# A change to a kernel

A Trainium2 kernel in raw Bass. Each change is traced through the code before it is run; then its result is given, and at the end why.

## The inputs

From the reference program:

~~~python
D_MODEL = 1024
BATCH = 1
SEQ = 512
DEPTH = 2
NSA_HEADS = 8
NSA_GROUPS = 2
NSA_HPG = NSA_HEADS // NSA_GROUPS
NSA_DK = 64
NSA_DV = 64
CMP_BLOCK = 32
CMP_STRIDE = 16
SLC_BLOCK = 64
N_SELECT = 16
WINDOW = 512
MLA_HEADS = 8
MLA_NOPE = 64
MLA_ROPE = 32
MLA_V = 64
MLA_Q_RANK = 384
MLA_KV_RANK = 256
ROPE_THETA = 10000.0
D_FF = 2816
N_MOD = 9
Q_BLOCK = 128
NORM_EPS = 1e-6
IN_SPLITS = (
    NSA_HEADS * NSA_DK,
    NSA_GROUPS * NSA_DK,
    NSA_GROUPS * NSA_DV,
    NSA_GROUPS * NSA_DK,
    NSA_GROUPS * NSA_DV,
    NSA_GROUPS * NSA_DK,
    NSA_GROUPS * NSA_DV,
    3 * NSA_HEADS,
    MLA_Q_RANK,
    MLA_KV_RANK,
    MLA_ROPE,
    2 * D_MODEL,
)
IN_TOTAL = sum(IN_SPLITS)
DEPTH_2 = 1
N_BRANCH = 4
BRANCH_WIDTH = 512
ML_HEADS = 4
ML_DK = 128
ML_DV = 128
FX_HEADS = 4
FX_DH = 128
LRU_WIDTH = 512
LRU_BLOCKS = 8
LRU_BLOCK = 64
CONV_WIDTH = 4
LRU_C = 8.0
GLA_HEADS = 4
GLA_DK = 64
GLA_DV = 128
GLA_RANK = 16
GLA_TAU = 16.0
D_FF_2 = 4 * D_MODEL
CHUNK = 64
def setup_inputs(seed=0):
    out = dict(first_inputs(seed))
    for name, value in second_inputs(seed + 1).items():
        if name != "x":
            out[name + "_2"] = value
    return out
def setup_inputs(seed=0):
    import zlib
    import numpy as np
    out = dict(_drawn_inputs(seed))
    spreads = {}
    factors = {'mla_q_norm': 8.0, 'mla_kv_norm': 3.878, 'fx_qnorm_g_2': 2.933, 'fx_knorm_g_2': 2.751}
    for name, (base, spread) in spreads.items():
        noise = np.random.default_rng([zlib.crc32(name.encode()), seed]).standard_normal(out[name].shape)
        drawn = base * np.exp(spread * noise) if base else spread * noise
        out[name] = __import__('jax').numpy.asarray(drawn.astype(out[name].dtype))
    for name, factor in factors.items():
        out[name] = (out[name] * factor).astype(out[name].dtype)
    return out
~~~

## The kernel

This version passes the check below. Parts that the changes do not touch are left out, as marked.

~~~python
S = 512
DM = 1024
FF1 = 22
FF2 = 32
NRAW = 5
NW = 3
AHEAD = 2
CHUNK_FF = 11
def chunks(n, step):
    return [(a, min(step, n - a)) for a in range(0, n, step)]
def plan():
    t, side = [], []
    def fm(name, nk, c):
        for k0, n in chunks(nk, 8):
            t.append((name, k0, n, c * 128, 128, True))
            if side:
                t.append(side.pop(0))
    def pair(n0, c0, n1, c1):
        t.append((n0, 0, 8, c0 * 128, 128, True))
        t.append((n1, 0, 8, c1 * 128, 128, True))
    def ffn(g, u, d, nf):
        for a, n in chunks(nf, CHUNK_FF):
# ... lines 23 to 39 left out
    def ada(l, groups):
        side.extend((f"ada{l}", 8 * g + k, 1, 0, 1024, False) for g in groups for k in range(8))
# ... lines 42 to 77 left out
    def tokens(name):
        for k0 in range(0, 8, 2):
            t.append((name, k0, 2, 0, 512, True))
    def gates(n):
        for m in range(8):
            fm("zg", 8, 8 * n + m)
    def merge(n):
        for m in range(8):
            fm(f"br{n}", 4, m)
# ... lines 87 to 112 left out
def columns():
    at, n = {}, 0
    for name, w in ([(f"{x}{l}", w) for l in range(2) for x, w in
                       (("bada", 72), ("qn", 3), ("kvn", 2), ("pek", 32), ("pev", 32))]
                    + [("fin", 8), ("n1", 8), ("n2", 8), ("bml", 13), ("bfx", 8), ("blru", 8), ("bgla", 8), ("bg", 32),
                       ("mlg", 4), ("fq", 1), ("fk", 1), ("cw", 16), ("cb", 4), ("lba", 4), ("lbx", 4), ("lam", 4),
                       ("gba", 2), ("glg", 4), ("half", 32),
                       ("ident", 128), ("ones", 128), ("sel", 512)]):
        at[name] = (n, w)
        n += w
    return at, n
def program(nc, A, OUT, stop=None):
# ... lines 125 to 128 left out
    ALU, ACT, AX = mybir.AluOpType, mybir.ActivationFunctionType, mybir.AxisListType
    MUL, ADD, SUB, MAX, MIN = ALU.mult, ALU.add, ALU.subtract, ALU.max, ALU.min
    V, SC, PO, TE = nc.vector, nc.scalar, nc.gpsimd, nc.tensor
    top = ExitStack()
    names = [0]
    def sem(name):
        return top.enter_context(nc.semaphore(name))
    class Queue:
        def __init__(self, name):
            self.sem, self.n, self.ops, self.seen = sem("s_" + name), 0, [], {}
        def __call__(self, waits, f, *args, inc=True, **named):
            need = {}
            for s, v in waits:
                if self.seen.get(s.name, 0) < v:
                    need[s.name] = (s, max(v, need.get(s.name, (s, 0))[1]))
            for k, (s, v) in need.items():
                self.seen[k] = v
            self.n += inc
            self.ops.append((list(need.values()), f, args, named, inc))
            return (self.sem, self.n)
        def last(self):
            return (self.sem, self.n)
        def run(self, eng):
            for waits, f, args, named, inc in self.ops:
                for s, v in waits:
                    eng.wait_ge(s, v)
                if f is not None:
                    i = f(*args, **named)
                    if inc:
                        i.then_inc(self.sem, 1)
        def dma(self, waits, s, dst, src):
            self(waits, lambda: nc.sync.dma_start(dst, src).then_inc(s, 16), inc=False)
    pe, act, dve, pool, sp = (Queue(x) for x in ("pe", "act", "dve", "pool", "sp"))
    def barrier():
        toks = [q.last() for q in (pe, act, dve, pool)]
        for q in (pe, act, dve, pool):
            q([t for t in toks if t[0] is not q.sem], None, inc=False)
    def sb(ctx, shape, dt=F32):
        names[0] += 1
        return ctx.enter_context(nc.sbuf_tensor(f"t{names[0]}", shape, dt))
    class Slot:
        def __init__(self, ap):
            self.ap, self.free, self.held = ap, [], False
        def done(self, *toks):
            self.free, self.held = list(toks), False
    class Ring:
        def __init__(self, slots):
            self.slots, self.i = slots, 0
        def take(self):
            s = self.slots[self.i % len(self.slots)]
            assert not s.held, "a buffer is taken before its release"
            self.i += 1
            s.held = True
            return s
        def next_held(self):
            return self.slots[self.i % len(self.slots)].held
    banks = [Slot(top.enter_context(nc.psum_tensor(f"ps{i}", [128, 512], F32))) for i in range(8)]
    B8 = Ring(banks)
# ... lines 187 to 189 left out
    raw = [sb(top, [128, 1024]) for _ in range(NRAW)]
# ... lines 191 to 195 left out
    tmp = Ring([Slot(sb(top, [128, 512])) for _ in range(4)])
    mod = sb(top, [128, 144])
    small = sb(top, [128, 96])
    def col(name, i=0, n=1):
        a, w = cols[name]
        assert i + n <= w
        return cst[:, a + i:a + i + n]
# ... lines 203 to 208 left out
    ntab = [0]
    def table(dst, src, *waits):
        sp.dma(waits, s_tab, dst, src)
        ntab[0] += 1
        return (s_tab, 16 * ntab[0])
# ... lines 214 to 217 left out
    IN = (s_in, 32)
# ... lines 219 to 222 left out
        def __init__(self):
            self.off, self.dma_n, self.split_n, self.next, self.released = 0, 0, 0, 0, set()
            self.rawfree = [[] for _ in range(NRAW)]
            self.wslots = Ring([Slot(i) for i in range(NW)])
            self.tiles = {}
        def load(self):
            i = self.dma_n
            name, k0, nk, c0, w, split = todo[i]
            n, s, off = nk * w, i % NRAW, self.off
            src = A["w"][off:off + 128 * n].rearrange("(p n) -> p n", p=128)
            sp.dma(self.rawfree[s], s_raw[s], raw[s][:, 0:n], src)
            self.off += 128 * n
            self.dma_n += 1
            t = Tile()
            t.i, t.n, t.w, t.raw, t.s = i, n, w, raw[s], s
            t.landed = (s_raw[s], 16 * (i // NRAW + 1))
            self.tiles[i] = t
        def release_raw(self, t, *toks):
            self.rawfree[t.s] = list(toks)
            self.released.add(t.i)
            while self.dma_n < len(todo) and self.dma_n - NRAW in self.released:
                self.load()
        def split(self):
            t = self.tiles[self.split_n]
            if todo[t.i][5]:
                w = self.wslots.take()
                t.slot, n = w, t.n
                h, lo = wh[w.ap], wl[w.ap]
                a = act([t.landed, *w.free], SC.activation, h[:, 0:n], t.raw[:, 0:n], ACT.Copy)
                t.tok = dve([a, t.landed, *w.free], V.tensor_tensor, lo[:, 0:n], t.raw[:, 0:n], h[:, 0:n].bitcast(F32), SUB)
                self.release_raw(t, t.tok)
            self.split_n += 1
        def get(self, name, k0, c0):
            i = self.next
            assert todo[i][0] == name and todo[i][1] == k0 and todo[i][3] == c0, (todo[i], name, k0, c0)
            self.next += 1
            while self.split_n <= i + AHEAD and self.split_n < self.dma_n:
                if self.split_n > i and todo[self.split_n][5] and self.wslots.next_held():
                    break
                self.split()
            t = self.tiles.pop(i)
            if todo[i][5]:
                w = t.w
                t.hi = lambda k: wh[t.slot.ap][:, k * w:(k + 1) * w]
                t.lo = lambda k: wl[t.slot.ap][:, k * w:(k + 1) * w]
            return t
        def done(self, t, tok):
            if todo[t.i][5]:
                t.slot.done(tok)
            else:
                self.release_raw(t, tok)
    st = Stream()
    for _ in range(NRAW):
        st.load()
    sp.dma([], s_in, x[:], A["x"].rearrange("(k p) s -> p k s", p=128))
    def mm(out, lhsT, rhs, start, stop, *waits, inc=False):
        return pe([*waits], TE.matmul, out, lhsT, rhs, start=start, stop=stop, inc=inc)
    class HL:
        def __init__(self, h, lo, n):
            self.h, self.l, self.tok = h, lo, [None] * n
    U = HL(uh, ul, 8)
    side = []
    def split_to(dst, k, src, *waits):
        a = act([*waits], SC.activation, dst.h[:, k, :], src, ACT.Copy)
        dst.tok[k] = dve([a, *waits], V.tensor_tensor, dst.l[:, k, :], src, dst.h[:, k, :].bitcast(F32), SUB)
        return dst.tok[k]
    def fm(bank, name, k0, nk, c, R, first=True, last=True, r0=None):
        r0 = k0 if r0 is None else r0
        k = 0
        for a, n in chunks(nk, 8):
            t = st.get(name, k0 + a, c * 128)
            for i in range(n):
                r = r0 + a + i
                s0, s1 = first and k == 0, last and k == nk - 1
                waits = [t.tok, R.tok[r]] + (bank.free if s0 else [])
                mm(bank.ap[:, :], t.hi(i), R.h[:, r, :], s0, False, *waits)
                mm(bank.ap[:, :], t.lo(i), R.h[:, r, :], False, False)
                tok = mm(bank.ap[:, :], t.hi(i), R.l[:, r, :], False, s1, inc=(i == n - 1))
                k += 1
            st.done(t, tok)
            if side:
                side.pop(0)()
        return tok
    def fm_steps(bank, name, c, R):
        t = st.get(name, 0, c * 128)
        for k in range(8):
            mm(bank.ap[:, :], t.hi(k), R.h[:, k, :], k == 0, False, t.tok, R.tok[k], *(bank.free if k == 0 else []))
            mm(bank.ap[:, :], t.lo(k), R.h[:, k, :], False, False)
            tok = mm(bank.ap[:, :], t.hi(k), R.l[:, k, :], False, k == 7, inc=(k == 7))
            if k == 7:
                st.done(t, tok)
            if k % 2:
                yield tok
    def fm_pair(b0, n0, c0, b1, n1, c1, R):
        ts = [st.get(n0, 0, c0 * 128), st.get(n1, 0, c1 * 128)]
        toks = [None, None]
        for k in range(8):
            for j, b in enumerate((b0, b1)):
                t = ts[j]
                mm(b.ap[:, :], t.hi(k), R.h[:, k, :], k == 0, False, t.tok, R.tok[k], *(b.free if k == 0 else []))
                mm(b.ap[:, :], t.lo(k), R.h[:, k, :], False, False)
                toks[j] = mm(b.ap[:, :], t.hi(k), R.l[:, k, :], False, k == 7, inc=(k == 7))
        for t, tok in zip(ts, toks):
            st.done(t, tok)
        return toks
# ... lines 328 to 343 left out
    def sumsq(ap, first, tok):
        if first:
            return pool([tok, *acc.free], PO.tensor_tensor, acc.ap[:], ap, ap, MUL)
        t = tmp.take()
        a = pool([tok, *t.free], PO.tensor_tensor, t.ap[:], ap, ap, MUL)
        b = pool([a], PO.tensor_tensor, acc.ap[:], acc.ap[:], t.ap[:], ADD)
        t.done(b)
        return b
# ... lines 352 to 367 left out
    def rstd_row(i, tok):
        dg = tmp.take()
        for b in range(4):
            a = dve([tok, *dg.free], V.tensor_scalar, dg.ap[:, 128 * b:128 * b + 128], ident, small[:, 32 + 4 * i + b:33 + 4 * i + b], None, MUL)
        bk = B8.take()
        bk.tok = mm(bk.ap[:, :], ones, dg.ap[:], True, True, a, *bk.free, inc=True)
        dg.done(bk.tok)
        return bk
    def apply(src, n, r, dst, scale, shift=None):
        free = pe.last()
        rest = []
# ... lines 379 to 391 left out
        return dst.tok[n - 1]
    def norm(src, n, parts, div, dst, scale, shift=None):
        t, used = rstd_cols([parts], [div], 1e-6)
        acc.done(used)
        for s in tail:
            s.done(used)
        tail.clear()
        return apply(src, n, rstd_row(0, t), dst, scale, shift)
# ... lines 400 to 402 left out
        def add(g, k):
            o = 72 * l + 8 * g
            t = st.get(f"ada{l}", 8 * g + k, 0)
            tok = dve([t.landed, tc], V.tensor_tensor_reduce, t.raw[:], t.raw[:], crow[:], 1.0, 0.0, MUL, ADD, mod[:, o + k:o + k + 1])
            st.done(t, tok)
            if k < 7:
                return
            tok = dve([tok, IN], V.tensor_tensor, mod[:, o:o + 8], mod[:, o:o + 8], col(f"bada{l}", 8 * g, 8), ADD)
            if g % 3 == 1:
                tok = dve([tok], V.tensor_scalar, mod[:, o:o + 8], mod[:, o:o + 8], 1.0, None, ADD)
            if g in (2, 8):
                tok = dve([tok], V.tensor_scalar, mod[:, o:o + 8], mod[:, o:o + 8], 0.5, None, MUL)
        return [lambda g=g, k=k: add(g, k) for g in groups for k in range(8)]
    def update(bank, tok, m, gate, sq, more=None):
# ... lines 417 to 444 left out
    def ffn(g, u, d, nf, gate, sq, extra=None, more=None):
        with ExitStack() as c:
# ... lines 447 to 449 left out
            H = HL(sb(c, [128, CHUNK_FF, 512], F32R), sb(c, [128, CHUNK_FF, 512], F32R), CHUNK_FF)
# ... lines 451 to 490 left out
    def attend(units, c, pt=None, spare=None, p=()):
        SB_, TB_, OB_ = Ring(banks[0:3]), Ring(banks[3:5] if spare else banks[3:6]), Ring(banks[5:7] if spare else banks[6:8])
        P = Ring([Slot(a) for a in p] + [Slot(sb(c, [128, 512])) for _ in range(4 - len(p))])
        PT = Ring([Slot(a) for a in pt or [sb(c, [128, 512]) for _ in range(3)]])
# ... lines 495 to 497 left out
        def s0(u):
            bk = SB_.take()
            L = u["L"]
            u["bk"], u["tq"] = bk, mm(bk.ap[:, 0:L], u["q"], u["k"], True, True, *u["waits"], *bk.free, inc=True)
        def s0b(u):
            bk, L, t = u["bk"], u["L"], u["tq"]
            bias, tb, slot = u["bias"]()
            p, s = P.take(), st4.take()
            u["p"], u["s"] = p, s
            a = dve([t, tb, *p.free, *s.free], V.tensor_tensor_reduce, p.ap[:, 0:L], bk.ap[:, 0:L], bias, 1.0, 3.0e38, ADD, MIN, s.ap[:, 0:1])
            bk.done(a)
            if slot is not None:
                slot.done(a)
            u["te"] = act([a], SC.activation, p.ap[:, 0:L], p.ap[:, 0:L], ACT.Exp, bias=s.ap[:, 0:1], scale=-1.0, accum_out=s.ap[:, 1:2])
# ... lines 512 to 558 left out
    SLOPE = [2.0 ** -(h + 1) for h in range(8)]
    def mla_nsa(l, oA, oB, toA, toB, c):
        with ExitStack() as c1:
# ... lines 562 to 625 left out
            with ExitStack() as c2:
                ckv, rope = oB[:, 0:2, :], oB[:, 2:4, :]
                cq, acc2 = mq[:, 4:7, :], mk[:, 7, :]
                Q = HL(sb(c2, [128, 3, 512], F32R), sb(c2, [128, 3, 512], F32R), 3)
                C = HL(sb(c2, [128, 2, 512], F32R), sb(c2, [128, 2, 512], F32R), 2)
# ... lines 631 to 713 left out
                def turn(dst, bank, t, j):
                    t0, t1 = tmp.take(), tmp.take()
                    a = dve([t, trope, *t0.free], V.tensor_tensor, t0.ap[64:96, :], bank.ap[64:96, :], rope[64:96, j, :], MUL)
                    b = dve([t, trope, *t1.free], V.tensor_tensor, t1.ap[64:96, :], bank.ap[96:128, :], rope[96:128, j, :], MUL)
                    o = pool([a, b, free], PO.tensor_tensor, dst, t0.ap[64:96, :], t1.ap[64:96, :], ADD)
                    t0.done(o)
                    t1.done(o)
                    return b, o
# ... lines 722 to 749 left out
            with ExitStack() as c2:
# ... lines 751 to 754 left out
                state = {}
                def bias_of(h, i, first, last):
                    def f():
                        if first:
                            s = bh.take()
                            state[h] = (s, dve([td, *s.free], V.tensor_scalar, s.ap[:], dist[:], -SLOPE[h], None, MUL))
                        s, t = state[h]
                        return s.ap[:, 384 - 128 * i:512], t, s if last else None
                    return f
                def close(o, tok, j):
                    def f(bk, t):
                        tok[j] = act([t], SC.activation, o[:, j, :], bk[:], ACT.Copy)
                        return tok[j]
                    return f
                for hh in range(4):
                    for i in range(4):
                        for br in range(2):
                            for g in range(2):
                                h = 4 * g + hh
                                units.append(dict(
                                    L=128 * i + 128, q=q[:, hh, 128 * i:128 * i + 128],
# ... lines 776 to 783 left out
                for j in range(4):
                    for i in range(4):
                        for h in (2 * j, 2 * j + 1):
                            p0 = 64 * (h % 2)
                            units.append(dict(
                                L=128 * i + 128, q=mq[0:96, h, 128 * i:128 * i + 128], k=mk[0:96, h, 0:128 * i + 128],
                                waits=[*tmq, *tmk, tmv], bias=lambda i=i: (mask[:, 384 - 128 * i:512], tmask, None), gate=None,
                                open=h % 2 == 0 and i == 0, first=True, end=True, pre=None,
                                out=lambda bk, p0=p0, i=i: bk[p0:p0 + 64, 128 * i:128 * i + 128],
# ... lines 793 to 796 left out
    def mix(l, gate):
        with ExitStack() as c:
# ... lines 799 to 801 left out
            OA = HL(sb(c, [128, 4, 512], F32R), sb(c, [128, 4, 512], F32R), 4)
            OB = HL(sb(c, [128, 4, 512], F32R), sb(c, [128, 4, 512], F32R), 4)
# ... lines 804 to 807 left out
            Y = HL(Yh, Yl, 8)
            for m in range(8):
# ... lines 810 to 824 left out
                s1.done(a)
                s0.done(split_to(Y, m, s0.ap[:], a))
            for m in range(8):
                b = B8.take()
                tok = fm(b, f"wo{l}", 0, 8, m, Y)
                tok = update(b, tok, m, gate, True)
            barrier()
        return tok
    def tokens(c, name, i):
        v = sb(c, [128, 4, 512])
        bt = tmp.take()
        tb = table(bt.ap[:], A["btok"][:, 512 * i:512 * i + 512], *bt.free)
        bs = tm(name, 8, 512, U, 2)
        for b in range(4):
            a = dve([bs[b].tok, tb], V.tensor_tensor, v[:, b, :], bs[b].ap[:], bt.ap[:], ADD)
            bs[b].done(a)
        bt.done(a)
        return v, a
    def feature(dst, name, i, bias, func=ACT.Identity, scale=1.0):
        b = B8.take()
        t = fm(b, name, 0, 8, i, U)
        a = act([t], SC.activation, dst, b.ap[:], func, bias=bias, scale=scale)
        b.done(a)
        return a
    def log_sigmoid(c, src, tok):
        t = sb(c, [128, 512])
        a = act([tok], SC.activation, t[:], src, ACT.Abs)
        a = act([a], SC.activation, t[:], t[:], ACT.Exp, scale=-1.0)
        a = act([a], SC.activation, t[:], t[:], ACT.Ln, bias=1.0)
        return dve([a, tok], V.scalar_tensor_tensor, t[:], src, 0.0, t[:], MIN, SUB), t
    class Gates:
        def __init__(self, n, sg, bgh, free):
            self.n, self.sg, self.bgh, self.free = n, sg, bgh, list(free)
            self.tok, self.m, self.tile, self.later = [None] * 8, 0, None, []
        def step(self, bank):
            if self.tile is None:
# ... lines 861 to 871 left out
        def settle(self):
            for i, b, t in self.later:
                a = act([t, *self.free], SC.activation, self.sg[:, i, :], b.ap[:], ACT.Tanh,
                        bias=self.bgh[:, 8 * self.n + i:8 * self.n + i + 1], scale=0.5)
                b.done(a)
                self.tok[i] = dve([a], V.tensor_scalar, self.sg[:, i, :], self.sg[:, i, :], 0.5, 0.5, MUL, ADD)
            self.later.clear()
        def __call__(self, n=1):
            for _ in range(n):
                self.settle()
                if self.m < 8:
                    self.step(lambda: banks[7])
        def run(self, n):
            for _ in range(n):
                if self.m < 8:
                    self.step(lambda: B8.take() if banks[7].held else banks[7])
        def flush(self):
            self.settle()
            while self.m < 8:
                self.run(4)
                self.settle()
    def merge(n, Y, merged, sg, g, tm_, out=None):
        g.flush()
        gone = pe.last()
        for m in range(8):
            b = B8.take()
            t = fm(b, f"br{n}", 0, 4, m, Y)
            if n == 0:
                a = dve([t, g.tok[m]], V.tensor_tensor, merged[:, m, :], sg[:, m, :], b.ap[:], MUL)
                b.done(a)
            else:
                a = dve([t, g.tok[m]], V.tensor_tensor, sg[:, m, :], sg[:, m, :], b.ap[:], MUL)
                b.done(a)
                a = dve([a, tm_[m]], V.tensor_tensor, merged[:, m, :], merged[:, m, :], sg[:, m, :], ADD)
            tm_[m] = a
            if out is not None:
                split_to(out, m, merged[:, m, :], a, gone)
    def head_norm(hs, toks, sq, gain, gate, Y, fill):
        ts = [pool([toks[h]], PO.tensor_tensor, sq[:, h, :], hs[:, h, :], hs[:, h, :], MUL) for h in range(4)]
        free = pe.last()
        fill.settle()
        fill.run(6)
        t, _ = rstd_cols([[(sq[:, h, :], ts[h])] for h in range(4)], [128], 1e-6)
        fill.run(2)
        rows = [rstd_row(h, t) for h in range(4)]
        fill.settle()
        fill.run(8)
        rest = []
        for h in range(5):
            if h < 4:
                r = rows[h]
                a = dve([r.tok], V.tensor_tensor, hs[:, h, :], hs[:, h, :], r.ap[:], MUL)
                r.done(a)
                a = dve([a], V.scalar_tensor_tensor, hs[:, h, :], hs[:, h, :], gain(h), gate[:, h, :], MUL, MUL)
                rest.append(act([a, free], SC.activation, Y.h[:, h, :], hs[:, h, :], ACT.Copy))
            if h > 0:
                Y.tok[h - 1] = dve([rest[h - 1], free], V.tensor_tensor, Y.l[:, h - 1, :], hs[:, h - 1, :], Y.h[:, h - 1, :].bitcast(F32), SUB)
    def second():
        B8.slots = banks[0:7]
        with ExitStack() as c:
            merged = sb(c, [128, 8, 512])
            Y = HL(sb(c, [128, 4, 512], F32R), sb(c, [128, 4, 512], F32R), 4)
            sg = sb(c, [128, 8, 512])
            tmg = [None] * 8
            bgh = sb(c, [128, 32])
            ffx = sb(c, [128, 512])
            rows = sb(c, [128, 512])
            nrm = dve([IN], V.tensor_scalar, bgh[:], col("bg", 0, 32), 0.5, None, MUL)
            act([nrm], None, inc=False)
            with ExitStack() as d:
                qk = sb(d, [128, 8, 512])
                mo = sb(d, [128, 4, 512])
                ai = sb(d, [4, 512])
# ... lines 945 to 949 left out
                for i in range(2):
                    b = (b0, b1)[i]
                    tqk = act([t01[i]], SC.activation, qk[:, i, :], b.ap[:], ACT.Identity, bias=col("bml", i))
                    b.done(tqk)
                for i in range(2, 8):
                    tqk = feature(qk[:, i, :], "zml", i, col("bml", i))
                b = B8.take()
                t = fm(b, "zml", 0, 8, 8, U)
                tr = act([t], SC.activation, rows[:], b.ap[:], ACT.Identity, bias=col("bml", 8))
                ti = act([t], SC.activation, ai[:], b.ap[64:68, :], ACT.Identity, bias=cst[64:68, cols["bml"][0] + 8:cols["bml"][0] + 9])
                b.done(ti)
                with ExitStack() as e:
                    tl, lf = log_sigmoid(e, rows[:], tr)
                    tF = dve([tl], V.tensor_tensor_scan, ffx[:], lf[:], lf[:], 0.0, ADD, ALU.bypass)
                for i in range(4):
                    bk = B8.take()
                    t = fm(bk, "zml", 0, 8, 9 + i, U)
                    a = dve([t], V.tensor_scalar, mo[:, i, :], bk.ap[:], col("bml", 9 + i), None, ADD)
                    bk.done(a)
                    a = act([a], SC.activation, mo[:, i, :], mo[:, i, :], ACT.Tanh, scale=0.5)
                    tmo = dve([a], V.tensor_scalar, mo[:, i, :], mo[:, i, :], 0.5, 0.5, MUL, ADD)
                v, tv = tokens(d, "zmlT", 0)
                fill = Gates(0, sg, bgh, [])
                a = dve([tF, ti], V.tensor_tensor, ai[:], ai[:], ffx[0:4, :], SUB)
                tm_ = dve([a], V.tensor_tensor_scan, mx[:], ai[:], ai[:], 0.0, MAX, MAX)
                tf = dve([tm_], V.tensor_tensor, fmx[:], mx[:], ffx[0:4, :], ADD)
                b = B8.take()
                for j in range(4):
                    t = pe([a, *b.free], TE.transpose, b.ap[:, 4 * j:4 * j + 4], ai[:, 128 * j:128 * j + 128], ident[0:4, 0:4])
                tac = dve([t], V.tensor_copy, acol[:].rearrange("p j h -> p (j h)"), b.ap[:, 0:16])
                b.done(tac)
                hs, hv = qk[:, 0:4, :], [None] * 4
                E = Ring([Slot(sb(d, [128, 512])) for _ in range(4)])
                for h in range(4):
# ... lines 984 to 986 left out
                    teb = mm(eb.ap[:], sel, fmx[:], True, True, tf, *eb.free, inc=True)
                    d0, d1 = tmp.take(), tmp.take()
                    te = act([teb, *d0.free], SC.activation, d0.ap[:], eb.ap[:], ACT.Exp, scale=-1.0)
                    eb.done(te)
# ... lines 991 to 1023 left out
            with ExitStack() as d:
# ... lines 1025 to 1064 left out
                for h in range(4):
                    for i in range(4):
                        def bias(h=h, i=i):
                            s, L = bh.take(), 128 * i + 128
                            a = dve([tfb, tfc, *s.free], V.tensor_scalar, s.ap[:, 0:L], fb[:, h, 0:L], fcol[:, i, h:h + 1], None, SUB)
                            a = dve([a, tmk], V.tensor_tensor, s.ap[:, L - 128:L], s.ap[:, L - 128:L], mask[:, 384:512], ADD)
                            return s.ap[:, 0:L], a, s
                        def close(bk, t, h=h):
                            return split_to(Y, h, bk[:], t, pe.last())
                        units.append(dict(
                            L=128 * i + 128, q=qk[:, h, 128 * i:128 * i + 128], k=qk[:, 4 + h, 0:128 * i + 128],
                            waits=[tqk, tv], bias=bias, gate=None, open=i == 0, first=True, end=True, pre=None,
                            out=lambda bk, i=i: bk[:, 128 * i:128 * i + 128],
                            v=lambda b, h=h: v[:, b, 128 * h:128 * h + 128], close=close if i == 3 else None))
                attend(units, d, [sq[:, 5 + i, :] for i in range(3)], fill, [ffx])
                ms.done(dve.last())
                fill.flush()
                barrier()
            merge(1, Y, merged, sg, fill, tmg)
            with ExitStack() as d:
                bd = sb(d, [128, 1024])
                t = st.get("lru", 0, 0)
                tbd = act([t.landed], SC.activation, bd[:], t.raw[:], ACT.Copy)
                st.done(t, tbd)
                sp8 = sb(d, [128, 4])
                s1 = sb(d, [128, 4])
                a = act([IN], SC.activation, s1[:], col("lam", 0, 4), ACT.Abs)
                a = act([a], SC.activation, s1[:], s1[:], ACT.Exp, scale=-1.0)
                a = act([a], SC.activation, s1[:], s1[:], ACT.Ln, bias=1.0)
                b_ = dve([IN], V.tensor_scalar, sp8[:], col("lam", 0, 4), -1.0, 0.0, MUL, MAX)
                a = dve([a, b_], V.tensor_tensor, sp8[:], sp8[:], s1[:], ADD)
                tsp = dve([a], V.tensor_scalar, sp8[:], sp8[:], -8.0, None, MUL)
                hb = sb(d, [128, 12])
                a = dve([IN], V.tensor_scalar, hb[:, 0:4], col("lba", 0, 4), 0.5, None, MUL)
                thb = dve([IN], V.tensor_scalar, hb[:, 4:8], col("lbx", 0, 4), 0.5, None, MUL)
                xc = sb(d, [128, 4, 512])
                xb = sb(d, [128, 2, 512])
                tx = [None] * 4
                for i in range(4):
                    a = feature(xb[:, i % 2, :], "zlru", i, col("blru", i)) if i < 2 else None
                    if a is None:
                        b = B8.take()
                        t = fm(b, "zlru", 0, 8, i, U)
                        a = act([t, tx[i - 2]], SC.activation, xb[:, i % 2, :], b.ap[:], ACT.Identity, bias=col("blru", i))
                        b.done(a)
                    src = xb[:, i % 2, :]
                    a = dve([a], V.tensor_scalar, xc[:, i, :], src, col("cw", 12 + i), col("cb", i), MUL, ADD)
                    for j in range(3):
                        n = 512 - (3 - j)
                        a = dve([a], V.scalar_tensor_tensor, xc[:, i, 3 - j:512], src[:, 0:n], col("cw", 4 * j + i), xc[:, i, 3 - j:512], MUL, ADD)
                    tx[i] = a
                gy = sb(d, [128, 4, 512])
                for i in range(4):
                    tgy = feature(gy[:, i, :], "zlru", 4 + i, col("blru", 4 + i), ACT.Gelu_apprx_tanh)
                fill = Gates(2, sg, bgh, tmg)
                R, I, T = sb(d, [128, 2, 512]), sb(d, [128, 2, 512]), sb(d, [128, 2, 512])
                for i in range(4):
                    j = i % 2
                    prev = dve.last()
                    ga, gx = B8.take(), B8.take()
                    t = mm(ga.ap[:], bd[:, 128 * i:128 * i + 128], xc[:, i, :], True, True, tbd, tx[i], *ga.free, inc=True)
                    a = act([t, thb, prev], SC.activation, R[:, j, :], ga.ap[:], ACT.Tanh, bias=hb[:, i:i + 1], scale=0.5)
                    ga.done(a)
                    t = mm(gx.ap[:], bd[:, 512 + 128 * i:640 + 128 * i], xc[:, i, :], True, True, *gx.free, inc=True)
                    a2 = act([t, thb, prev], SC.activation, I[:, j, :], gx.ap[:], ACT.Tanh, bias=hb[:, 4 + i:5 + i], scale=0.5)
                    gx.done(a2)
                    fill()
                    a = dve([a], V.tensor_scalar, R[:, j, :], R[:, j, :], 0.5, 0.5, MUL, ADD)
                    a = dve([a, tsp], V.tensor_scalar, R[:, j, :], R[:, j, :], sp8[:, i:i + 1], None, MUL)
                    a2 = dve([a2], V.tensor_scalar, I[:, j, :], I[:, j, :], 0.5, 0.5, MUL, ADD)
                    a2 = dve([a2], V.tensor_tensor, I[:, j, :], I[:, j, :], xc[:, i, :], MUL)
                    e1 = act([a], SC.activation, T[:, j, :], R[:, j, :], ACT.Tanh, scale=-1.0)
                    e2 = act([a], SC.activation, R[:, j, :], R[:, j, :], ACT.Exp)
                    s = tmp.take()
                    a = dve([e2, *s.free], V.tensor_tensor, s.ap[:], R[:, j, :], R[:, j, :], MUL)
                    a = dve([a, e1], V.scalar_tensor_tensor, T[:, j, :], s.ap[:], 1.0, T[:, j, :], ADD, MUL)
                    s.done(a)
                    a = act([a], SC.activation, T[:, j, :], T[:, j, :], ACT.Sqrt)
                    a = dve([a, a2], V.tensor_tensor, T[:, j, :], T[:, j, :], I[:, j, :], MUL)
                    a = dve([a], V.tensor_tensor_scan, xc[:, i, :], R[:, j, :], T[:, j, :], 0.0, MUL, ADD)
                    a = dve([a, tgy], V.tensor_tensor, xc[:, i, :], xc[:, i, :], gy[:, i, :], MUL)
                    fill()
                    split_to(Y, i, xc[:, i, :], a, tgy)
                barrier()
            merge(2, Y, merged, sg, fill, tmg)
            with ExitStack() as d:
                qk = sb(d, [128, 4, 512])
                gg = sb(d, [128, 4, 512])
                hs = sb(d, [128, 4, 512])
                bc, kd = hs[:, 0:2, :], hs[:, 2:4, :]
                t = st.get("gwa", 0, 0)
                with ExitStack() as e:
                    for i in range(2):
                        b = B8.take()
                        tok = mm(b.ap[:], t.raw[96:112, 128 * i:128 * i + 128], rows[96:112, :], True, True, t.landed, tr, *b.free, inc=True)
                        la = sb(e, [128, 512])
                        a = act([tok], SC.activation, la[:], b.ap[:], ACT.Identity, bias=col("gba", i))
                        b.done(a)
                        a, lt = log_sigmoid(e, la[:], a)
                        a = dve([a], V.tensor_scalar, lt[:], lt[:], 1.0 / 16.0, None, MUL)
                        m = sb(e, [128, 512])
                        z = dve([], V.memset, m[:], 1.0)
                        z = dve([z], V.memset, m[:].rearrange("p (n s) -> p n s", s=64)[:, :, 0:1], 0.0)
                        tbc = dve([a, z], V.tensor_tensor_scan, bc[:, i, :], m[:], lt[:], 0.0, MUL, ADD)
                    st.done(t, tok)
                    barrier()
                for i in range(4):
                    tqk = feature(qk[:, i, :], "zgla", i, col("bgla", i))
                dec = sb(d, [128, 2, 8])
                E1 = sb(d, [128, 2, 512])
                for i in range(2):
                    last = bc[:, i, :].rearrange("p (n s) -> p n s", s=64)[:, :, 63:64]
                    tdec = act([tbc], SC.activation, dec[:, i, :].unsqueeze(2), last, ACT.Exp)
                    a = dve([tbc], V.tensor_tensor, kd[:, i, :].rearrange("p (n s) -> p n s", s=64), last.broadcast_to([128, 8, 64]),
                            bc[:, i, :].rearrange("p (n s) -> p n s", s=64), SUB)
                    a = act([a], SC.activation, kd[:, i, :], kd[:, i, :], ACT.Exp)
                    a0 = act([tbc], SC.activation, E1[:, i, :], bc[:, i, :], ACT.Exp)
                    tq = dve([a0, tqk], V.scalar_tensor_tensor, qk[:, i, :], qk[:, i, :], 0.125, E1[:, i, :], MUL, MUL)
                    tkd = dve([a, tqk], V.tensor_tensor, kd[:, i, :], kd[:, i, :], qk[:, 2 + i, :], MUL)
                    a = act([tq], SC.activation, E1[:, i, :], bc[:, i, :], ACT.Exp, scale=-1.0)
                    tk = dve([a, tkd], V.tensor_tensor, qk[:, 2 + i, :], qk[:, 2 + i, :], E1[:, i, :], MUL)
                for i in range(4):
                    bk = B8.take()
                    t = fm(bk, "zgla", 0, 8, 4 + i, U)
                    s = tmp.take()
                    a = act([t, *s.free], SC.activation, s.ap[:], bk.ap[:], ACT.Identity, bias=col("bgla", 4 + i))
                    bk.done(a)
                    b_ = act([a], SC.activation, gg[:, i, :], s.ap[:], ACT.Tanh, scale=0.5)
                    b_ = dve([b_], V.tensor_scalar, gg[:, i, :], gg[:, i, :], 0.5, 0.5, MUL, ADD)
                    tgg = dve([a, b_], V.tensor_tensor, gg[:, i, :], gg[:, i, :], s.ap[:], MUL)
                    s.done(tgg)
                v, tv = tokens(d, "zglaT", 2)
                fill = Gates(3, sg, bgh, tmg)
                mask = sb(d, [128, 512])
                tmk = table(mask[:], A["cmask"], pe.last(), act.last(), dve.last(), pool.last())
                kdT = E1
                for i in range(2):
                    b = B8.take()
                    for j in range(4):
                        t = pe([tkd, *b.free], TE.transpose, b.ap[:, 128 * j:128 * j + 128], kd[:, i, 128 * j:128 * j + 128], ident)
                    tkt = act([t, tk], SC.activation, kdT[:, i, :], b.ap[:], ACT.Copy)
                    b.done(tkt)
                fill()
                st_ = sb(d, [128, 2, 8, 128])
                z = dve([], V.memset, st_[:, :, 0, :], 0.0)
                tst = z
                for i in range(2):
# ... lines 1212 to 1222 left out
                    for b in bk:
                        b.done(tst)
                    fill()
                hv = [None] * 4
                for h in range(4):
                    i, p0 = h // 2, 64 * (h % 2)
                    b = B8.take()
                    for j in range(4):
                        sl = slice(128 * j, 128 * j + 128)
                        t = mm(b.ap[:, sl], qk[p0:p0 + 64, 2 + i, sl], qk[p0:p0 + 64, i, sl], True, True, tq, tk, *b.free, inc=True)
                    s = tmp.take()
                    a = dve([t, tmk, *s.free], V.tensor_tensor, s.ap[:], b.ap[:], mask[:], MUL)
                    b.done(a)
                    fill()
                    b = B8.take()
                    for j in range(4):
                        sl = slice(128 * j, 128 * j + 128)
                        mm(b.ap[:, sl], v[:, j, 128 * h:128 * h + 128], s.ap[:, sl], True, False, a, *b.free)
                        for n in (2 * j, 2 * j + 1):
                            t = mm(b.ap[:, 64 * n:64 * n + 64], st_[p0:p0 + 64, i, n, :], qk[p0:p0 + 64, i, 64 * n:64 * n + 64],
                                   False, n == 2 * j + 1, tst, inc=True)
                    s.done(t)
                    hv[h] = act([t], SC.activation, hs[:, h, :], b.ap[:], ACT.Copy)
                    b.done(hv[h])
                barrier()
                head_norm(hs, hv, qk, lambda h: col("glg", h), gg, Y, fill)
                barrier()
            merge(3, Y, merged, sg, fill, tmg, U)
            for m in range(8):
                b = B8.take()
                tok = fm(b, "wo2", 0, 8, m, U)
                tok = update(b, tok, m, None, True)
            barrier()
        B8.slots = banks
        return tok
    for k in range(8):
        tok = sumsq(x[:, k, :], k == 0, IN)
    tok = [(acc.ap, tok)]
    done = [0]
    class Stop(Exception):
        pass
    def stage():
        done[0] += 1
        if stop is not None and done[0] == stop:
            raise Stop
    try:
        for f in ada(0, [0, 1], crow0, tcrow0):
            f()
        begin.close()
        fs = ExitStack()
        for l in range(2):
            for p in range(3):
# ... lines 1275 to 1308 left out
        tok = second()
# ... lines 1310 to 1318 left out
    def _(e):
        sp.run(e)
    @block.tensor
    def _(e):
        pe.run(e)
    @block.vector
    def _(e):
        dve.run(e)
    @block.scalar
    def _(e):
        act.run(e)
    @block.gpsimd
    def _(e):
        pool.run(e)
    top.close()
def tables():
# ... lines 1335 to 1343 left out
    tok = np.arange(4)[:, None] * 128 + p[None, :]
    d = (n * 16 + 31)[None, None, :] - tok[:, :, None]
    bc = np.where(d[:, :, None, :] <= 0, -slope[None, None, :, None] * d[:, :, None, :], f(1.0e30)).astype(f)
    bc = bc[:, :, [h for i in range(4) for h in (i, 4 + i)], :]
# ... lines 1348 to 1357 left out
    return {"dist": dist, "mask": mask, "bcmp": bcmp, "rope": rope.reshape(128, 1024), "cmask": np.tile(cm, (1, 4))}
def arrange(x):
# ... lines 1360 to 1362 left out
    M = {}
    def diag(blocks):
        n = len(blocks)
        a, b = blocks[0].shape
        out = np.zeros((n * a, n * b), f)
        for i, m in enumerate(blocks):
            out[i * a:i * a + a, i * b:i * b + b] = m
        return out
# ... lines 1371 to 1393 left out
    at, pieces, bias = 0, {}, {}
# ... lines 1395 to 1399 left out
    def pack(p, shape):
        out = np.zeros(shape, f)
        for n, o in (("mf", 0), ("ff", 32), ("mi", 64), ("ga", 96)):
            out[..., o:o + p[n].shape[-1]] = p[n]
        return out
# ... lines 1405 to 1420 left out
    for name, k0, nk, c0, w, _ in todo:
# ... lines 1422 to 1426 left out
    def put(name, a):
        o, n = cols[name]
        assert a.shape == (128, n), (name, a.shape, n)
        cst[:, o:o + n] = a
# ... lines 1431 to 1456 left out
def kernel(**inputs):
    import numpy as np
    import concourse.bacc as bacc
    from concourse import mybir
    from concourse.bass_utils import run_bass_kernel_spmd
    arrays = arrange(inputs)
    nc = bacc.Bacc("TRN2", target_bir_lowering=False, num_devices=1)
    A = {n: nc.dram_tensor(n, a.shape, mybir.dt.float32, kind="ExternalInput").ap() for n, a in arrays.items()}
    out = nc.dram_tensor("out", (DM, S), mybir.dt.float32, kind="ExternalOutput").ap()
    program(nc, A, out)
    r = run_bass_kernel_spmd(nc, [arrays], core_ids=[0])
    return np.ascontiguousarray(np.asarray(r.results[0]["out"]).T)[None]
~~~

## The check

Each version is built for the chip and then run in the instruction-level simulator with its race detector on. The run must end, and the outputs must be finite and agree with the reference within bounds. A version can fail by a data race, a semaphore race, a deadlock, NaN or inf, wrong values, a read of memory that it has not written, or a refusal by the build. The simulator fills memory that was never written with NaN and refuses most reads of bytes that still belong to an earlier tile.

## Change 1, to the kernel above

~~~diff
--- before.py
+++ after.py
@@ -161,7 +161,7 @@
     pe, act, dve, pool, sp = (Queue(x) for x in ("pe", "act", "dve", "pool", "sp"))
     def barrier():
         toks = [q.last() for q in (pe, act, dve, pool)]
-        for q in (pe, act, dve, pool):
+        for q in (act, dve, pool):
             q([t for t in toks if t[0] is not q.sem], None, inc=False)
     def sb(ctx, shape, dt=F32):
         names[0] += 1
@@ -846,12 +846,11 @@
         a = act([t], SC.activation, dst, b.ap[:], func, bias=bias, scale=scale)
         b.done(a)
         return a
-    def log_sigmoid(c, src, tok):
-        t = sb(c, [128, 512])
-        a = act([tok], SC.activation, t[:], src, ACT.Abs)
-        a = act([a], SC.activation, t[:], t[:], ACT.Exp, scale=-1.0)
-        a = act([a], SC.activation, t[:], t[:], ACT.Ln, bias=1.0)
-        return dve([a, tok], V.scalar_tensor_tensor, t[:], src, 0.0, t[:], MIN, SUB), t
+    def log_sigmoid(t, src, tok):
+        a = act([tok], SC.activation, t, src, ACT.Abs)
+        a = act([a], SC.activation, t, t, ACT.Exp, scale=-1.0)
+        a = act([a], SC.activation, t, t, ACT.Ln, bias=1.0)
+        return dve([a, tok], V.scalar_tensor_tensor, t, src, 0.0, t, MIN, SUB), t
     class Gates:
         def __init__(self, n, sg, bgh, free):
             self.n, self.sg, self.bgh, self.free = n, sg, bgh, list(free)
@@ -958,9 +957,11 @@
                 tr = act([t], SC.activation, rows[:], b.ap[:], ACT.Identity, bias=col("bml", 8))
                 ti = act([t], SC.activation, ai[:], b.ap[64:68, :], ACT.Identity, bias=cst[64:68, cols["bml"][0] + 8:cols["bml"][0] + 9])
                 b.done(ti)
-                with ExitStack() as e:
-                    tl, lf = log_sigmoid(e, rows[:], tr)
-                    tF = dve([tl], V.tensor_tensor_scan, ffx[:], lf[:], lf[:], 0.0, ADD, ALU.bypass)
+                ls = tmp.take()
+                act(ls.free, None, inc=False)
+                tl, lf = log_sigmoid(ls.ap[:], rows[:], tr)
+                tF = dve([tl], V.tensor_tensor_scan, ffx[:], lf, lf, 0.0, ADD, ALU.bypass)
+                ls.done(tF)
                 for i in range(4):
                     bk = B8.take()
                     t = fm(bk, "zml", 0, 8, 9 + i, U)
@@ -1098,7 +1099,8 @@
                 a = dve([IN], V.tensor_scalar, hb[:, 0:4], col("lba", 0, 4), 0.5, None, MUL)
                 thb = dve([IN], V.tensor_scalar, hb[:, 4:8], col("lbx", 0, 4), 0.5, None, MUL)
                 xc = sb(d, [128, 4, 512])
-                xb = sb(d, [128, 2, 512])
+                R, I, T = (sb(d, [128, 4, 512]) for _ in range(3))
+                xb = R[:, 0:2, :]
                 tx = [None] * 4
                 for i in range(4):
                     a = feature(xb[:, i % 2, :], "zlru", i, col("blru", i)) if i < 2 else None
@@ -1117,61 +1119,65 @@
                 for i in range(4):
                     tgy = feature(gy[:, i, :], "zlru", 4 + i, col("blru", 4 + i), ACT.Gelu_apprx_tanh)
                 fill = Gates(2, sg, bgh, tmg)
-                R, I, T = sb(d, [128, 2, 512]), sb(d, [128, 2, 512]), sb(d, [128, 2, 512])
+                tT, tI, tE = [None] * 4, [None] * 4, [None] * 4
                 for i in range(4):
-                    j = i % 2
-                    prev = dve.last()
                     ga, gx = B8.take(), B8.take()
                     t = mm(ga.ap[:], bd[:, 128 * i:128 * i + 128], xc[:, i, :], True, True, tbd, tx[i], *ga.free, inc=True)
-                    a = act([t, thb, prev], SC.activation, R[:, j, :], ga.ap[:], ACT.Tanh, bias=hb[:, i:i + 1], scale=0.5)
+                    a = act([t, thb, tx[3]], SC.activation, R[:, i, :], ga.ap[:], ACT.Tanh, bias=hb[:, i:i + 1], scale=0.5)
                     ga.done(a)
                     t = mm(gx.ap[:], bd[:, 512 + 128 * i:640 + 128 * i], xc[:, i, :], True, True, *gx.free, inc=True)
-                    a2 = act([t, thb, prev], SC.activation, I[:, j, :], gx.ap[:], ACT.Tanh, bias=hb[:, 4 + i:5 + i], scale=0.5)
+                    a2 = act([t, thb], SC.activation, I[:, i, :], gx.ap[:], ACT.Tanh, bias=hb[:, 4 + i:5 + i], scale=0.5)
                     gx.done(a2)
                     fill()
-                    a = dve([a], V.tensor_scalar, R[:, j, :], R[:, j, :], 0.5, 0.5, MUL, ADD)
-                    a = dve([a, tsp], V.tensor_scalar, R[:, j, :], R[:, j, :], sp8[:, i:i + 1], None, MUL)
-                    a2 = dve([a2], V.tensor_scalar, I[:, j, :], I[:, j, :], 0.5, 0.5, MUL, ADD)
-                    a2 = dve([a2], V.tensor_tensor, I[:, j, :], I[:, j, :], xc[:, i, :], MUL)
-                    e1 = act([a], SC.activation, T[:, j, :], R[:, j, :], ACT.Tanh, scale=-1.0)
-                    e2 = act([a], SC.activation, R[:, j, :], R[:, j, :], ACT.Exp)
+                    a = dve([a], V.tensor_scalar, R[:, i, :], R[:, i, :], 0.5, 0.5, MUL, ADD)
+                    a = dve([a, tsp], V.tensor_scalar, R[:, i, :], R[:, i, :], sp8[:, i:i + 1], None, MUL)
+                    tT[i] = act([a], SC.activation, T[:, i, :], R[:, i, :], ACT.Tanh, scale=-1.0)
+                    tE[i] = act([a], SC.activation, R[:, i, :], R[:, i, :], ACT.Exp)
+                    a2 = dve([a2], V.tensor_scalar, I[:, i, :], I[:, i, :], 0.5, 0.5, MUL, ADD)
+                    tI[i] = dve([a2], V.tensor_tensor, I[:, i, :], I[:, i, :], xc[:, i, :], MUL)
+                    fill()
+                for i in range(4):
                     s = tmp.take()
-                    a = dve([e2, *s.free], V.tensor_tensor, s.ap[:], R[:, j, :], R[:, j, :], MUL)
-                    a = dve([a, e1], V.scalar_tensor_tensor, T[:, j, :], s.ap[:], 1.0, T[:, j, :], ADD, MUL)
-                    s.done(a)
-                    a = act([a], SC.activation, T[:, j, :], T[:, j, :], ACT.Sqrt)
-                    a = dve([a, a2], V.tensor_tensor, T[:, j, :], T[:, j, :], I[:, j, :], MUL)
-                    a = dve([a], V.tensor_tensor_scan, xc[:, i, :], R[:, j, :], T[:, j, :], 0.0, MUL, ADD)
-                    a = dve([a, tgy], V.tensor_tensor, xc[:, i, :], xc[:, i, :], gy[:, i, :], MUL)
+                    a = dve([tE[i], *s.free], V.tensor_tensor, s.ap[:], R[:, i, :], R[:, i, :], MUL)
+                    tT[i] = dve([a, tT[i]], V.scalar_tensor_tensor, T[:, i, :], s.ap[:], 1.0, T[:, i, :], ADD, MUL)
+                    s.done(tT[i])
                     fill()
-                    split_to(Y, i, xc[:, i, :], a, tgy)
+                for i in range(4):
+                    tT[i] = act([tT[i]], SC.activation, T[:, i, :], T[:, i, :], ACT.Sqrt)
+                for i in range(5):
+                    if i < 4:
+                        a = dve([tT[i], tI[i]], V.tensor_tensor, T[:, i, :], T[:, i, :], I[:, i, :], MUL)
+                        a = dve([a], V.tensor_tensor_scan, xc[:, i, :], R[:, i, :], T[:, i, :], 0.0, MUL, ADD)
+                        tx[i] = dve([a, tgy], V.tensor_tensor, xc[:, i, :], xc[:, i, :], gy[:, i, :], MUL)
+                        tE[i] = act([tx[i]], SC.activation, Y.h[:, i, :], xc[:, i, :], ACT.Copy)
+                        fill(3)
+                    if i > 0:
+                        Y.tok[i - 1] = dve([tE[i - 1]], V.tensor_tensor, Y.l[:, i - 1, :], xc[:, i - 1, :], Y.h[:, i - 1, :].bitcast(F32), SUB)
                 barrier()
             merge(2, Y, merged, sg, fill, tmg)
             with ExitStack() as d:
                 qk = sb(d, [128, 4, 512])
                 gg = sb(d, [128, 4, 512])
                 hs = sb(d, [128, 4, 512])
+                E1 = sb(d, [128, 2, 512])
                 bc, kd = hs[:, 0:2, :], hs[:, 2:4, :]
                 t = st.get("gwa", 0, 0)
-                with ExitStack() as e:
-                    for i in range(2):
-                        b = B8.take()
-                        tok = mm(b.ap[:], t.raw[96:112, 128 * i:128 * i + 128], rows[96:112, :], True, True, t.landed, tr, *b.free, inc=True)
-                        la = sb(e, [128, 512])
-                        a = act([tok], SC.activation, la[:], b.ap[:], ACT.Identity, bias=col("gba", i))
-                        b.done(a)
-                        a, lt = log_sigmoid(e, la[:], a)
-                        a = dve([a], V.tensor_scalar, lt[:], lt[:], 1.0 / 16.0, None, MUL)
-                        m = sb(e, [128, 512])
-                        z = dve([], V.memset, m[:], 1.0)
-                        z = dve([z], V.memset, m[:].rearrange("p (n s) -> p n s", s=64)[:, :, 0:1], 0.0)
-                        tbc = dve([a, z], V.tensor_tensor_scan, bc[:, i, :], m[:], lt[:], 0.0, MUL, ADD)
-                    st.done(t, tok)
-                    barrier()
+                m = gg[:, 0, :]
+                z = dve([], V.memset, m, 1.0)
+                z = dve([z], V.memset, m.rearrange("p (n s) -> p n s", s=64)[:, :, 0:1], 0.0)
+                for i in range(2):
+                    b = B8.take()
+                    tok = mm(b.ap[:], t.raw[96:112, 128 * i:128 * i + 128], rows[96:112, :], True, True, t.landed, tr, *b.free, inc=True)
+                    la = gg[:, 1 + i, :]
+                    a = act([tok], SC.activation, la, b.ap[:], ACT.Identity, bias=col("gba", i))
+                    b.done(a)
+                    a, lt = log_sigmoid(E1[:, i, :], la, a)
+                    a = dve([a], V.tensor_scalar, lt, lt, 1.0 / 16.0, None, MUL)
+                    tbc = dve([a, z], V.tensor_tensor_scan, bc[:, i, :], m, lt, 0.0, MUL, ADD)
+                st.done(t, tok)
                 for i in range(4):
                     tqk = feature(qk[:, i, :], "zgla", i, col("bgla", i))
                 dec = sb(d, [128, 2, 8])
-                E1 = sb(d, [128, 2, 512])
                 for i in range(2):
                     last = bc[:, i, :].rearrange("p (n s) -> p n s", s=64)[:, :, 63:64]
                     tdec = act([tbc], SC.activation, dec[:, i, :].unsqueeze(2), last, ACT.Exp)
@@ -1189,7 +1195,7 @@
                     s = tmp.take()
                     a = act([t, *s.free], SC.activation, s.ap[:], bk.ap[:], ACT.Identity, bias=col("bgla", 4 + i))
                     bk.done(a)
-                    b_ = act([a], SC.activation, gg[:, i, :], s.ap[:], ACT.Tanh, scale=0.5)
+                    b_ = act([a, tbc], SC.activation, gg[:, i, :], s.ap[:], ACT.Tanh, scale=0.5)
                     b_ = dve([b_], V.tensor_scalar, gg[:, i, :], gg[:, i, :], 0.5, 0.5, MUL, ADD)
                     tgg = dve([a, b_], V.tensor_tensor, gg[:, i, :], gg[:, i, :], s.ap[:], MUL)
                     s.done(tgg)
@@ -1244,8 +1250,7 @@
                     s.done(t)
                     hv[h] = act([t], SC.activation, hs[:, h, :], b.ap[:], ACT.Copy)
                     b.done(hv[h])
-                barrier()
-                head_norm(hs, hv, qk, lambda h: col("glg", h), gg, Y, fill)
+                head_norm(hs, hv[3:] * 4, qk, lambda h: col("glg", h), gg, Y, fill)
                 barrier()
             merge(3, Y, merged, sg, fill, tmg, U)
             for m in range(8):
~~~

### Trace

1. Hunks in order.
 - `barrier()`: the loop that receives the waits drops `pe`; `toks` still includes `pe.last()`.
 - `log_sigmoid`: takes a destination AP instead of allocating a [128,512] tile.
 - ML part: the scratch tile becomes a `tmp` slot `ls`, with a wait-only entry on `act`.
 - LRU: `R, I, T` grow to [128,4,512]; `xb` becomes `R[:, 0:2, :]`.
 - LRU loop: one loop becomes four, `prev` is gone, Y is written by an explicit Copy and subtraction, and there are more `fill` calls.
 - GLA: `E1` is allocated earlier, `m` and `la` lie in `gg`, `lt` lies in `E1`, and an inner `barrier()` is dropped.
 - GLA gate: the Tanh into `gg` gains `tbc`.
 - `head_norm`: the preceding `barrier()` goes, and its tokens become `hv[3:] * 4`.

2. Barrier: does PE now touch something too early? PE writes only PSUM, and the printed writes carry `*b.free` on a bank's first matmul. PE reads of SBUF need producer tokens. `fm` waits `t.tok, R.tok[r]`; attention units pass `waits`; the ML transposes wait `a`; `teb` waits `tf`; `ga` waits `tbd, tx[i]`; `gwa` waits `t.landed, tr`. The `gx` matmul has only `*gx.free`, but it follows `ga` on PE and reads the same `bd` and `xc[:, i, :]`, already waited for. The constants `ident` and `ones` are read in `rstd_row` behind a DVE operation in a chain that starts from `IN`.

3. The other direction is reuse of freed SBUF after PE has read it. `toks` keeps `pe.last()`, so act, dve and pool still wait for PE before writing over a closed stack. The SP queue was never in the barrier; the GLA `table(mask...)` names all four last tokens. Unfinished gate steps may have matmuls past the last increment, but `fm_steps` reads `U` and weight slots, which outlive these stacks. The direct waits on act, dve and pool do not pass through PE. PE operations in the omitted parts of `attend`, `rstd_cols`, `step` and the omitted ML/FoX lines cannot be checked.

4. `ls`: who orders the first write? `act(ls.free, None, inc=False)` emits the waits on the Activation queue, even when `f` is None. Abs follows with `tr`, Exp and Ln wait on the previous token, the DVE operation waits on Ln, the scan waits `tl`, and `ls.done(tF)` follows. The slot is released before `tokens` takes `bt`, so no `assert not s.held` is provoked here. Ring order shifts by one, while each later printed taker uses its own free list.

5. Space for LRU, since it grows by 8 KiB. Bytes per partition: `bd` 4096, `sp8` 16, `s1` 16, `hb` 48, `xc` 8192, three tiles 24576, `gy` 8192, together 45136. GLA already reached `qk` 8192, `gg` 8192, `hs` 8192, `dec` 64, `E1` 4096, `v` 8192, `mask` 2048, `st_` 8192, together 47168, on the same base. LRU stays below that peak by about 2 KiB, and GLA's final total does not change.

6. `xb` over `R`: can a gate Tanh overwrite conv input? For i=0 the act waits `tx[3]`, the last conv operation on DVE, whose semaphore value exceeds those of `tx[0..2]`. `R[:, 0]` and `R[:, 1]` are therefore free; i=2 and i=3 use untouched slices. During the conv, i=2 writes `xb[:, 0]` after `tx[0]`, and i=3 writes `xb[:, 1]` after `tx[1]`.

7. Dropping `prev`: does `I[:, i, :]` or `T[:, i, :]` need it? Each i has its own slice, written first by act, so no earlier reader in the loop exists. Act passed the FoX barrier, which covers the previous tenants of the bytes.

8. Loop bodies, i=0: `a` scales R after the Tanh; `tT[0]` reads R into T, then `tE[0]` exponentiates R in place. The write follows the read of the same indices on act, as `e2` followed `e1` in the kernel above. `tI[0]` waits `a2`. Second loop: R*R waits `tE[i]`; T's update waits `a, tT[i]`; `s.done` records that update. Sqrt waits it. The algebra matches the old form: (exp² + 1)·tanh(−a), root, times I, then the scan. All of `tE` is consumed by loop two before loop four reassigns it.

9. The scan writes `xc[:, i, :]`: are the `ga` and `gx` reads over? `tI[i]` is a DVE operation that waited `a2`, which waited the `gx` token, later than `ga`. The last DVE read of xc is `tI` itself, named on the multiply before the scan. That closes this reuse for i=0, 2 and 3 alike.

10. Y: `tE[i] = act([tx[i]] ...)` names neither PE nor `tgy`. Could merge(1) still be reading Y? Act earlier issued the `zlru` bias operations, each waiting a PE token issued after merge(1)'s matmuls; matmuls complete in program order by the Trainium skill. The Y.h write is behind those waits. `Y.l` waits `tE[i-1]`, which follows both that wait and `tx[i-1]`, so xc and Y.h are complete. The five trips set `Y.tok[0]` through `Y.tok[3]`.

11. Extra `fill`: call arguments sum to 4·2 + 4 + 4·3 = 24 instead of 8. No other `st.get` occurs between the `zlru` tiles and `merge(2)`, whose `flush` takes the remaining gate tiles, so weight order holds. `__call__` settles before each step, stops at `m` = 8, and uses bank 7, which lies outside `B8.slots`. Every wait names an already traced operation, so no cycle is formed in the printed code.

12. GLA scratch: `m = gg[:, 0]` is memset after DVE's LRU barrier; the second memset waits the first, and the scan waits `z`. `la` is written by act before Abs reads it after `a`. `lt` in `E1[:, i]` is finished by DVE. Later writers: Tanh into `gg[:, 0..2]` waits `tbc`, DVE's last scan, after all reads of `m` and `la`; `a0` into `E1` also waits `tbc`. The dropped barrier guarded the inner tiles that no longer exist; `st.done(t, tok)` still holds the raw slot for PE.

13. `head_norm` without the barrier: pool writes `qk` as `sq`. It waits `hv[3]`, an act token behind the last PE matmul, so all four heads' reads of qk are over, and all of `hs` is written. Earlier DVE accesses to qk are behind `tq, tk`, which PE waited for. DVE's overwrite of hs waits `r.tok`, downstream of the pool squares. Y writes carry `free = pe.last()`. The repeated list gives exactly four entries.

14. Weighing: the riskiest new access is pool's write over qk without a barrier, closed by `hs, hv[3:] * 4`; next is Y.h in LRU, closed by act's earlier waits on `zlru`. PE's removal from the barrier is closed by explicit tokens in the printed lines. Some residual doubt stays with omitted PE operations. The forecast is a pass.

Verdict before the run: it passes the check (chance of passing: 86 in 100).

### Result

The version passed the check.

## Why change 1 passed

A near version failed with a data race:

~~~text
RaceCondition: Single-core race (core 0)
WRITE(t137) without proper synchronization with prior op READ(t137) which is PE instruction #12821, but this WRITE is only synchronized with PE instructions through #12820.
Prior Instruction I-15749 :  PE Matmult out=[dt.float32@ps2_set:[[512, 128], [1, 128]]] in=[dt.float32@t137_set+131072:[[2048, 64], [1, 128]], dt.float32@t137_set+132096:[[2048, 64], [1, 128]]] start_tensor_calc=True stop_tensor_calc=True tile_size=(64, 128) tile_position=(64, 0)  update:S[s_pe]++1
[cut]
~~~

From that version to this one:

~~~diff
--- before.py
+++ after.py
@@ -1251,5 +1251,5 @@
                     hv[h] = act([t], SC.activation, hs[:, h, :], b.ap[:], ACT.Copy)
                     b.done(hv[h])
-                head_norm(hs, hv, qk, lambda h: col("glg", h), gg, Y, fill)
+                head_norm(hs, hv[3:] * 4, qk, lambda h: col("glg", h), gg, Y, fill)
                 barrier()
             merge(3, Y, merged, sg, fill, tmg, U)
~~~

It holds because `hv[3:] * 4` makes every Pool square wait for the last head. The change drops the `barrier()` before `head_norm`, whose squares write `sq`, here `qk`. Two heads share each slice: `i, p0 = h // 2, 64 * (h % 2)`, so heads 0 and 1 both read slices 0 and 2, in different partition halves, while a square writes a whole slice.

The near version passed `hv`. Its message names the READ: a 64-row matmul at `t137_set+131072` and `+132096`. With 2048 elements per row, these are partition 64, slices 0 and 2: head 1's first score matmul, with tile position (64, 0). The WRITE's instruction is not printed; likely it is the square for h = 0, which waited only for `hv[0]`. PE order known through #12820 would then end at head 0's last matmul, and #12821 is head 1's first.

`hv[3]` is an act token that waited head 3's last matmul; the Trainium skill states that matmuls complete in program order, so all reads of `qk` precede it. In the original kernel the `barrier()` gave Pool that wait. The deciding rule, a write must be ordered after every earlier read of its bytes, is the message's.

The trace in hindsight. Step 13 decided it: it names Pool's write over `qk` and closes it with `hv[3]`. It does not spell out that heads 0 and 1 share slice 0, which is why `hv[0]` would not be enough. The sums recount: 45136 and 47168 bytes, 2032 apart, and 24 `fill` steps against 8. Steps 3 and 13 lean on left-out lines (`attend`, `rstd_cols`, `step`), and step 11 on `step`; step 5's total omits any allocation in the unprinted GLA lines. The pass settles these doubts for the simulator, including PE's removal from the `barrier()` receivers; no chip run is shown.

To carry over. When a barrier before a scratch write is replaced by per-item tokens, check whether the written slice is shared by several items' reads; the write must wait for the last reader, not for the item with the same index.
